# A change to a kernel

A Trainium2 kernel in raw Bass. Each change is traced through the code before it is run; then its result is given, and at the end why.

## The inputs

From the reference program:

~~~python
D_MODEL = 2048
BATCH = 1
SEQ = 256
DEPTH = 2
N_A_LAYERS = max(DEPTH // 2, 1)
N_B_LAYERS = DEPTH - N_A_LAYERS
SSM_EXPAND = 2
D_INNER = SSM_EXPAND * D_MODEL
SSM_HEAD_DIM = 64
SSM_HEADS = D_INNER // SSM_HEAD_DIM
SSM_GROUPS = 8
D_STATE = 128
D_CONV = 4
CHUNK = 128
GN = SSM_GROUPS * D_STATE
CONV_DIM = D_INNER + 2 * GN
D_IN_PROJ = D_INNER + CONV_DIM + SSM_HEADS
ATT_HEAD_DIM = 64
ATT_HEADS = D_MODEL // ATT_HEAD_DIM
KV_HEADS = 4
Q_PER_KV = ATT_HEADS // KV_HEADS
Q_WIDTH = ATT_HEADS * ATT_HEAD_DIM
KV_WIDTH = KV_HEADS * ATT_HEAD_DIM
WINDOW = 128
ROT_DIM = ATT_HEAD_DIM // 4
ROPE_THETA = 500000.0
ALPHA = (2.0 * DEPTH) ** 0.25
BETA = (8.0 * DEPTH) ** -0.25
EPS = 1e-5
DEPTH_2 = 1
N_MIXERS = 2
GRID_W = 64
NA_HEADS = 16
NA_HEAD_DIM = D_MODEL // NA_HEADS
WIN_H = 8
WIN_W = 16
ML_PROJ_FACTOR = 2
ML_INNER = ML_PROJ_FACTOR * D_MODEL
ML_HEADS = 4
ML_HEAD_DIM = ML_INNER // ML_HEADS
ML_QKV_BLOCK = 4
ML_CONV_K = 4
ML_CHUNK = 64
MLP_HIDDEN = 4 * D_MODEL
def setup_inputs(seed=0):
    out = dict(first_inputs(seed))
    for name, value in second_inputs(seed + 1).items():
        if name != "x":
            out[name + "_2"] = value
    return out
def setup_inputs(seed=0):
    import zlib
    import numpy as np
    out = dict(_drawn_inputs(seed))
    spreads = {}
    factors = {'a_conv_b': 5.252,
     'a_norm_w': 7.383,
     'kv_b': 8.0,
     'b_q_bias': 8.0,
     'b_sinks': 8.0,
     'norm_mix_2': 7.775,
     'norm_mlp_2': 9.415,
     'na_q_gain_2': 8.0,
     'na_k_gain_2': 8.0,
     'na_rel_bias_2': 2.903}
    for name, (base, spread) in spreads.items():
        noise = np.random.default_rng([zlib.crc32(name.encode()), seed]).standard_normal(out[name].shape)
        drawn = base * np.exp(spread * noise) if base else spread * noise
        out[name] = __import__('jax').numpy.asarray(drawn.astype(out[name].dtype))
    for name, factor in factors.items():
        out[name] = (out[name] * factor).astype(out[name].dtype)
    return out
~~~

## The kernel

This version passes the check below. Parts that the changes do not touch are left out, as marked.

~~~python
import numpy as np
import concourse.bass as bass
from concourse import mybir
from concourse.alu_op_type import AluOpType as ALU
from contextlib import ExitStack
F32 = mybir.dt.float32
F32R = mybir.dt.float32r
I32 = mybir.dt.int32
ACT = mybir.ActivationFunctionType
AX = mybir.AxisListType
P = 128
T = 256
D = 2048
GROUPS = 8
# ... lines 15 to 32 left out
    before = np.where(i[None, :] <= i[:, None], 0.0, NEG)
# ... lines 34 to 47 left out
    def __init__(self, stage, n, src, first, nk, feat=False, apart=None):
        self.stage, self.n, self.src, self.first, self.nk, self.feat, self.apart = stage, n, src, first, nk, feat, apart
        self.rows = 4 if feat else 2
        self.tiles = nk // self.rows
def plan():
    units, slots = [], []
    def unit(*args, **kw):
        units.append(Unit(*args, **kw))
        return [(len(units) - 1, j) for j in range(units[-1].tiles)]
    def held_back(a, b, *others):
        for part in (a[:-2], b[:-2], a[-2:], b[-2:], *others):
            slots.extend(part)
    def woven(a, b):
        for pair in zip(a, b):
            slots.extend(pair)
    def features(stage, n, src):
        return unit(stage, n, src, 4 * n, 16, feat=True)
    for g in range(GROUPS):
        a, b, c = (features("in", 3 * g + m, "w_in") for m in range(3))
        if g == 0:
            woven(a, b)
        else:
            slots.extend(a + b)
        slots.extend(c)
        slots.extend(unit("z", g, "w_z", 8 * g, 16))
    held_back(*[unit("ao", n, "w_ao", 16 * n, 32, apart="end" if n == 3 else None) for n in range(4)])
# ... lines 74 to 81 stand in the diff
    for n in range(4):
        slots.extend(unit("k2", n, "w_qkv", 32 + 16 * n, 16))
        slots.extend(unit("q2", n, "w_qkv", 40 + 16 * n, 16))
    slots.extend(unit("v2", 3, "w_qkv", 24, 16))
    held_back(*[unit("o", n, "w_o", 8 * n, 16) for n in range(4)])
    for half in range(2):
        for n in range(8):
            slots.extend(unit("w1", 8 * half + n, "w_1", 8 * (8 * half + n), 16))
        held_back(*[unit("w2", 4 * half + n, "w_2", 64 * half + 16 * n, 32, apart="end" if half and n == 3 else None) for n in range(4)])
    visits = []
    i = 0
    while i < len(slots):
        u, j = slots[i]
        n = units[u].tiles
        for _ in range(PAUSES.get((units[u].stage, units[u].n, j), 0)):
# ... lines 97 to 129 left out
def marks(units, slots, visits):
    last = {}
# ... lines 132 to 139 left out
    for n, at in enumerate(sorted(set(last.values()))):
        count[at] = n + 1
    for key, at in last.items():
# ... lines 143 to 150 left out
def feed(slots, visits):
    n = len(slots)
    out = [([], [], []) for _ in visits]
    sync, high, low = out[0]
# ... lines 155 to 157 left out
    def advance(orders, done, reach, limit=None):
        sync, high, low = orders
# ... lines 160 to 182 left out
UNITS, SLOTS, VISITS = plan()
MARK, USED, END, AT, HALF = marks(UNITS, SLOTS, VISITS)
FEED = feed(SLOTS, VISITS)
INDEX = {(x.stage, x.n): u for u, x in enumerate(UNITS)}
ASIDE = [SLOTS.index((INDEX[stage, 0], 2)) for stage in ("kv", "v2")]
ORDER = [(g, n) for g in range(GROUPS) for n in ("B", "C", "x0", "x1", "x2", "x3")]
def ended(stage, n, half=1):
    return AT[INDEX[stage, n], half]
# ... lines 191 to 197 left out
TURNED = turned_tiles()
TURNED_AT = {(k, t): n + 1 for n, (ks, ts) in enumerate(TURNED) for k in ks for t in ts}
SEMS = ("act", "dve",
        "second", "high", "low", "aside", "weights", "x_high", "x_low",
        "par", "cst", "wd", "wd_high", "wd_low", "cwb",
        "ones", "dt_raw", "dt_in", "dt_e", "dt_al", "dt", "dt_t", "dt_tok", "da", "cum_ps", "cum_sb", "decs", "cum_out", "cum_in",
        "part", "sum", "ev", "conv", "tanh", "made", "z_tanh", "z_made", "row_turned", "row_stored", "row_loaded", "cb_ps", "cb", "x_turned", "x_stored", "x_loaded", "xc", "dec", "mm", "y_ps", "ysum", "gated", "sq", "ssum", "ms", "rr", "rr_ps", "yn",
# ... lines 205 to 211 stand in the diff
class Waits:
    def __init__(self, eng, own=None):
        self.eng, self.mine, self.seen, self.told = eng, own, {}, 0
    def wait_ge(self, sem, n):
        if self.seen.get(sem.name, 0) < n:
            self.eng.wait_ge(sem, n)
            self.seen[sem.name] = n
    def own(self, instruction):
        instruction.then_inc(self.mine, 1)
        self.told += 1
        return self.told
# ... lines 223 to 238 left out
def build(nc, a):
    ctx = ExitStack()
    with ctx:
        S = {name: ctx.enter_context(nc.semaphore("s_" + name)) for name in SEMS}
# ... lines 243 to 247 left out
        class Region:
            def __init__(self, at, n):
                self.at, self.end = at, at + n
            def __call__(self, name, shape, dt=F32):
                n = -(-4 * int(np.prod(shape[1:])) // 32) * 32
                t = nc.alloc_sbuf_tensor_at(name, shape, dt, offset=base + self.at, align_bytes=32)
                self.at += n
                assert self.at <= self.end, (name, self.at, self.end)
                return t
        ps = ctx.enter_context(nc.psum_tensor("ps", [P, 8, 512], F32))
# ... lines 258 to 262 left out
        XT, YT = ring.end, ring.end + 32768
# ... lines 264 to 267 left out
        area = Region(XT, 32768)
# ... lines 269 to 301 left out
        scratch = nc.dram_tensor("scratch", [64, T], F32).ap()
        x1_way = nc.dram_tensor("x1_way", [T, D], F32).ap()
        x_way = nc.dram_tensor("x_way", [GROUPS, P, 1024], F32).ap()
        z_way = nc.dram_tensor("z_way", [GROUPS, P, 1024], F32).ap()
        x_squares = Region(YT + 61440, 4096)("x_squares", [P, 1024])
        x_rows = Region(YT + 28672, 4096)("x_rows", [P, 2, 512])
        area = Region(YT, 65536)
        yhi = area("yhi", [P, 32, T], F32R)
        ylo = area("ylo", [P, 32, T], F32R)
        area = Region(REST, RESTN)
        lngb = area("lngb", [P, 2, D])
        att = Region(REST, 16384)
        vt = area("vt", [P, 2, 256])
        lnt = Region(area.at, 8192)("lnt", [P, 4, 512])
# ... lines 316 to 322 stand in the diff
        ghi = area("ghi", [P, 16, T], F32R)
        glo = area("glo", [P, 16, T], F32R)
        ot = area("ot", [P, 16, T])
        qt = area("qt", [P, 2, 512])
        qT = area("qT", [P, 4, T])
# ... lines 328 to 331 left out
        p_squares = [Region(YT + at, 3072)(f"p_squares{i}", [P, 768]) for i, at in enumerate((12288, 28672))]
        p_way = nc.dram_tensor("p_way", [16, P, 768], F32).ap()
        area = Region(REST, RESTN)
# ... lines 335 to 341 left out
        k_way = nc.dram_tensor("k_way", [4 + QUERIES_BY_DRAM, P, 1024], F32).ap()
        area = Region(YT, 65536)
# ... lines 344 to 349 left out
        area = Region(YT, 65536)
        hhi = area("hhi", [P, 32, T], F32R)
        hlo = area("hlo", [P, 32, T], F32R)
        area = Region(REST, 12288)
# ... lines 354 to 359 left out
        h_way = nc.dram_tensor("h_way", [16, P, 1024], F32).ap()
# ... lines 361 to 384 left out
        def banks(u):
            return (0, 1) if u % 2 == 0 else (2, 3)
# ... lines 387 to 433 left out
        def sync_program(eng):
            w = Waits(eng)
            side = Side()
            def fetch(kind, i, n):
# ... lines 438 to 442 left out
                if i >= NL:
                    w.wait_ge(S["weights"], USED[i - NL])
# ... lines 445 to 457 left out
            def turned_weights(Q, pr):
# ... lines 459 to 464 left out
                blocks = p_way[n, :, :].rearrange("(i b) (c x) -> c b i x", i=4, c=4)
                for c in range(4):
                    eng.dma_start(pts[pr][32 * c:32 * c + 32, :, :, :, :].rearrange("p i m k a -> p i (m k a)"), blocks[c]).then_inc(S[f"p_loaded{pr}"], 16)
                yield
            def turned_keys(n, queries):
# ... lines 470 to 475 left out
                blocks = k_way[m, :, :].rearrange("(i b) (c x) -> c b i x", i=4, c=4)
                for c in range(4):
                    eng.dma_start(k_rows[32 * c:32 * c + 32, :, :, :, :].rearrange("p i t h a -> p i (t h a)"), blocks[c]).then_inc(S["k_loaded"], 16)
                yield
            def turned_hidden(U):
# ... lines 481 to 485 left out
                blocks = h_way[U, :, :].rearrange("(i a) (c x) -> c a i x", i=4, c=4)
                for c in range(4):
                    eng.dma_start(h_rows[32 * c:32 * c + 32, :, :], blocks[c]).then_inc(S["h_loaded"], 16)
# ... lines 489 to 511 left out
        def gpsimd_program(eng):
            w = Waits(eng)
            def lows_aside(layer):
                i = ASIDE[layer]
                w.wait_ge(S["high"], high_at(i))
                eng.tensor_tensor(wlo[:, i % NL, 0:512], raw[:, i % NL, 0:512], whi[:, i % NH, 0:512].bitcast(F32), ALU.subtract).then_inc(S["aside"], 1)
                for n in range(3):
# ... lines 519 to 522 left out
                    eng.tensor_tensor(xlo[:, o[0], o[1]], lnt[:, at % 4, 0:P * len(ks)].rearrange("p (k t) -> p k t", k=len(ks)),
                                      xhi[:, o[0], o[1]].bitcast(F32), ALU.subtract).then_inc(S["ln_low"], 1)
# ... lines 525 to 529 left out
            for g in range(GROUPS):
# ... lines 531 to 534 left out
                eng.dma_start(x_way[g, :, :], x_squares[:, :]).then_inc(S["x_stored"], 16)
                w.wait_ge(S["x_stored"], 16 * (g + 1))
                w.wait_ge(S["xc"], 4 * g)
                blocks = x_way[g, :, :].rearrange("(i a) (t c x) -> c a t i x", i=4, t=2, c=4)
                for c in range(4):
                    eng.dma_start(x_rows[32 * c:32 * c + 32, :, :].rearrange("p t (i x) -> p t i x", i=4), blocks[c]).then_inc(S["x_loaded"], 16)
                w.wait_ge(S["row_turned"], g + 1)
                eng.dma_start(z_way[g, :, :], x_squares[:, :]).then_inc(S["row_stored"], 16)
                w.wait_ge(S["row_stored"], 16 * (g + 1))
                w.wait_ge(S["gated"], 4 * g)
                blocks = z_way[g, :, :].rearrange("(i a) (c x) -> c a i x", i=4, c=4)
                for c in range(4):
                    eng.dma_start(z_rows[32 * c:32 * c + 32, :, :], blocks[c]).then_inc(S["row_loaded"], 16)
            w.wait_ge(S["gated"], 4 * GROUPS)
# ... lines 549 to 559 left out
            w.wait_ge(S["affine"], 8)
            for n in range(4):
                c = slice(512 * n, 512 * n + 512)
                for row in range(2):
                    eng.dma_start(x1_way[:, c].rearrange("(c t r) d -> r c t d", t=2, r=2)[row], res[64 * row:64 * row + 64, :, c]).then_inc(S["x1_out"], 16)
# ... lines 565 to 570 stand in the diff
            lows_aside(1)
            w.wait_ge(S["v2"], 2)
            eng.memset(pt2[:, :, :], 0.0).then_inc(S["zeros"], 1)
            for n in range(4):
                if n > 1:
# ... lines 576 to 584 stand in the diff
                    eng.dma_start(x3_rows[n % 2][32 * c:32 * c + 32, :, :], blocks[c]).then_inc(S["row_loaded"], 16)
        def scalar_program(eng):
            w = Waits(eng, S["act"])
            own, mine = w.own, S["act"]
            side = Side()
            def act(func, out, x, **kw):
                return eng.activation(out, x, func, **kw)
            def copy(out, x, **kw):
                return eng.activation(out, x, ACT.Copy, **kw)
            def high(kind, i, n):
                if kind == "x":
                    k = slice(i, i + n)
                    w.wait_ge(s_x[chunk(i)], 16)
                    copy(xhi[:, k, :], xraw[:, k, :]).then_inc(S["x_high"], 1)
# ... lines 599 to 601 left out
                if i >= NH:
                    w.wait_ge(S["weights"], USED[i - NH])
                copy(whi[:, i % NH, c], raw[:, i % NL, c]).then_inc(S["high"], 1)
            def time_steps():
                w.wait_ge(S["wd"], 16)
                copy(wdhl[:, :, 0, :], wd[:, :, :]).then_inc(S["wd_high"], 1)
# ... lines 608 to 612 left out
                act(ACT.Exp, e1, e1, scale=-1.0).then_inc(S["dt_e"], 1)
                w.wait_ge(S["par"], 16)
                act(ACT.Exp, al, R("alog", rows=64)).then_inc(S["dt_al"], 1)
            def copy_others(u, out, columns=False):
                w.wait_ge(S["weights"], END[u, 0])
                w.wait_ge(S["weights"], END[u, 1])
                others = main_and_rest(u)[1]
                if columns:
                    return copy(in_columns(out), by_columns(others))
                return copy(out, others)
            def in_proj(n):
                yield
                w.wait_ge(S["conv"], 2 * (n - 1))
                copy_others(INDEX["in", n], sums[:, n % 2, :, :]).then_inc(S["part"], 1)
                yield 2
                w.wait_ge(S["sum"], n + 1)
                for b, (g, x) in enumerate(blocks_of[n]):
                    if x[0] == "x":
                        w.wait_ge(S["ysum"], 4 * (g - 2) + int(x[1]) + 1)
                        w.wait_ge(S["row_turned"], g)
# ... lines 633 to 636 left out
                    act(ACT.Identity, place(g, x), sums[:, n % 2, b, :], bias=shift, scale=t[3]).then_inc(S["ev"], 1)
                yield 3
                for b, x in enumerate(blocks_of[n]):
                    w.wait_ge(S["made"], 2 * (n - 1) + b + 1)
                    w.wait_ge(S["conv"], 2 * n + b + 1)
                    act(ACT.Tanh, th[:, b, :], place(*x)).then_inc(S["tanh"], 1)
            def gate_values(g):
# ... lines 644 to 646 left out
                for t in range(2):
                    w.wait_ge(S["weights"], END[u, t])
                    act(ACT.Tanh, gate_of(g)[:, t, :], ps[:, banks(u)[t], :], scale=0.5).then_inc(S["z_tanh"], 1)
                yield
            def scan(g):
                for h in range(8):
# ... lines 653 to 663 left out
                    act(ACT.Exp, dec[:, h % 2, :].rearrange("p (b q) -> p b q", b=3)[:, 0:3:2, :],
                        arg[:, h % 2, :].rearrange("p (b q) -> p b q", b=2), scale=-1.0).then_inc(S["dec"], 1)
# ... lines 666 to 673 left out
                for j in range(4):
                    w.wait_ge(S["yn"], 4 * g + j + 1)
                    copy(yhi[:, 4 * g + j, :], y2[:, j, :]).then_inc(S["y_high"], 1)
            def turned(layer, n):
                at = 11 * layer + n
                ks, tiles = TURNED[n]
                width = P * len(tiles)
                buf, bank = lnt[:, at % 4, :], ps[:, 4 + at % 4, :]
# ... lines 682 to 687 left out
                for j, k in enumerate(ks):
                    scale, shift = (R("g0", k), R("b0", k)) if layer == 0 else (gm[:, k:k + 1], bm[:, k:k + 1])
                    last = act(ACT.Identity, buf[:, j * width:j * width + width], bank[:, j * width:j * width + width], scale=scale, bias=shift)
                last.then_inc(S["ln_ev"], 1)
# ... lines 692 to 714 left out
            def keys():
                yield 7
                for half in range(2):
                    w.wait_ge(S["kt_ps"], half + 1)
                    copy(kt[:, 2 * half:2 * half + 2, :], ps[:, 4 + half, :].rearrange("p (h t) -> p h t", h=2)).then_inc(S["kt"], 1)
                    yield
            def queries(g):
                w.wait_ge(S["sc_ps"], 8 * g)
                for half in range(2):
                    w.wait_ge(S["qt_ps"], 2 * g + half + 1)
                    copy(qT[:, 2 * half:2 * half + 2, :], ps[:, 4 + half, :].rearrange("p (j t) -> p j t", j=2), scale=0.125).then_inc(S["qt"], 1)
                yield
            def quad(Q):
# ... lines 728 to 733 left out
                        x = sms[:, (4 * Q + i) % 8, r]
                        act(ACT.Exp, x, x, bias=nm[:, i, t:t + 1], accum_out=ss[:, i, t:t + 1]).then_inc(S["ex"], 1)
                    if i in (1, 2):
                        yield
                yield 7
# ... lines 739 to 755 stand in the diff
                for t in range(2):
                    w.wait_ge(S["weights"], END[u, t])
                    act(ACT.Identity, v2[:, t, 512 * n:512 * n + 512], ps[:, banks(u)[t], :], scale=r1[:, t:t + 1]).then_inc(S["v2"], 1)
                yield
            def head_norm(m):
                u = INDEX[("k2", "q2")[m % 2], m // 2]
                yield
                w.wait_ge(S["squares"], 8)
                for t in range(2):
                    for h in range(4):
                        c = 4 * t + h
                        w.wait_ge(S["weights"], END[u, t])
                        w.wait_ge(S["hsq"], 8 * m + c)
                        act(ACT.Square, junk[:, 0:P], ps[:, banks(u)[t], h * P:h * P + P], accum_out=hs[:, c:c + 1]).then_inc(S["hsq"], 1)
# ... lines 770 to 773 left out
                for t in range(2):
                    for h in range(4):
                        c = 4 * t + h
                        act(ACT.Identity, kq[:, m % 2, t, h * P:h * P + P], ps[:, banks(u)[t], h * P:h * P + P], scale=hr[:, c:c + 1]).then_inc(S["hn"], 1)
                    yield 1 if t == 0 else 6 if m % 2 == 0 else 7 if by_dram else 3
                w.wait_ge(S["s2_ps"], 4 * (m // 2))
                for half in range(2):
                    if m % 2 == 0:
                        w.wait_ge(S["r1"], 3)
                        w.wait_ge(S["k_loaded"], 64 * (m + 1))
                        act(ACT.Identity, kT2[:, :, half * P:half * P + P].rearrange("p h (i a) -> p h i a", i=4), k_rows[:, :, half, :, :].rearrange("p i h a -> p h i a"), scale=gqk).then_inc(S["kq_t"], 1)
                    elif by_dram:
                        w.wait_ge(S["k_loaded"], 64 * (m + 1))
                        copy(qT2[:, :, half * P:half * P + P].rearrange("p h (i a) -> p h i a", i=4), k_rows[:, :, half, :, :].rearrange("p i h a -> p h i a")).then_inc(S["kq_t"], 1)
                    else:
                        w.wait_ge(S["kq_ps"], half + 1)
                        o = ps[:, 4 + half, :]
                        copy(qT2[:, 2 * half:2 * half + 2, :], o.rearrange("p (j t) -> p j t", j=2)).then_inc(S["kq_t"], 1)
            def near(n):
# ... lines 793 to 802 left out
                def turned_to(pr):
# ... lines 804 to 809 left out
                    copy(o[:, :, 2 * KEYS - P:2 * KEYS], x[:, :, 1, :]).then_inc(S["p2"], 1)
                def part(m):
# ... lines 812 to 814 left out
                    copy(hi, both).then_inc(S["o_high"], 1)
# ... lines 816 to 823 left out
            def into_x(n):
                if n < BY_DRAM:
                    yield 9
                    w.wait_ge(S["x3_scaled"], n + 1)
                    for t in range(2):
                        copy(x3_columns(xhi, n, t), x3_turned_rows(n, t)).then_inc(S["x3_high"], 2)
                    return
                yield 3
                for half in range(2):
                    w.wait_ge(S["x3_ps"], 2 * (n - BY_DRAM) + half + 1)
                    for i in range(2):
                        k = 4 * n + 2 * half + i
                        act(ACT.Identity, xhi[:, k, :], ps[:, 4 + (2 * n + half) % 4, i * T:i * T + T], scale=R("mlp", k)).then_inc(S["x3_high"], 1)
# ... lines 837 to 840 left out
            def hidden(U):
# ... lines 842 to 844 left out
                for t in range(2):
                    w.wait_ge(S["weights"], END[u, t])
                    act(ACT.Relu, rl[:, t, :], ps[:, banks(u)[t], :]).then_inc(S["relu"], 1)
                yield 9
                if U >= 8:
                    w.wait_ge(S["weights"], END[INDEX["w2", 3], 1])
                w.wait_ge(S["h_loaded"], 64 * (U + 1))
                copy(hidden_columns(hhi, U), h_rows[:, :, :].rearrange("p i (m b) -> p m i b", m=8)).then_inc(S["h_high"], 1)
# ... lines 853 to 855 left out
            for g in range(GROUPS):
                side.at(scan_at(g) + 2, scan(g))
                side.at(ended("z", g), gate_values(g))
            side.at(ended("ao", 3, 0), layer_norm(0))
            side.at(ended("kv", 0), keys())
            for g in range(4):
# ... lines 862 to 868 stand in the diff
                side.at(values_at(n), values(n))
            for n in range(4):
                side.at(ended("k2", n), head_norm(2 * n))
                side.at(ended("q2", n), head_norm(2 * n + 1))
# ... lines 873 to 879 left out
            for v, orders in enumerate(FEED):
                for order in orders[1]:
                    high(*order)
                side.turn(v)
            side.rest(len(VISITS) - 1)
        def vector_program(eng):
# ... lines 886 to 888 left out
            def tt(op, out, x, y):
                return eng.tensor_tensor(out, x, y, op)
# ... lines 891 to 894 left out
            def stt(out, x, s, op, y, op2):
                return eng.scalar_tensor_tensor(out, x, s, y, op, op2)
            def low(kind, i, n):
                if kind == "x":
                    k = slice(i, i + n)
                    w.wait_ge(S["x_high"], chunk(i) + 1)
                    tt(ALU.subtract, xlo[:, k, :], xraw[:, k, :], xhi[:, k, :].bitcast(F32)).then_inc(S["x_low"], 1)
                    return
                c = slice(512, 1024) if i in ASIDE else halves(i)[n or 0]
                w.wait_ge(S["high"], high_at(i, n))
                tt(ALU.subtract, wlo[:, i % NL, c], raw[:, i % NL, c], whi[:, i % NH, c].bitcast(F32)).then_inc(S["low"], 1)
# ... lines 906 to 918 left out
            def time_steps():
                w.wait_ge(S["wd_high"], 1)
                tt(ALU.subtract, wdhl[:, :, 1, :], wd[:, :, :], wdhl[:, :, 0, :].bitcast(F32)).then_inc(S["wd_low"], 1)
# ... lines 922 to 951 left out
                stt(dt, p, 2.0, ALU.mult, mx, ALU.add).then_inc(S["dt"], 1)
# ... lines 953 to 966 left out
                tt(ALU.subtract, decs[:, 2, :], ps[:, 7, T + 128:T + 192], decs[:, 0, :]).then_inc(S["decs"], 1)
# ... lines 968 to 1037 left out
            def add_parts(u, out, columns=False):
                main = main_and_rest(u)[0]
                if columns:
                    return tt(ALU.add, in_columns(out), by_columns(main), in_columns(out))
                return tt(ALU.add, out, main, out)
            def in_proj(n):
                yield 2 if n else 1
                w.wait_ge(S["part"], n + 1)
                add_parts(INDEX["in", n], sums[:, n % 2, :, :]).then_inc(S["sum"], 1)
                yield 2 if n else 3
                last = {}
                for s in (1, 2, 3):
                    for b in range(2):
# ... lines 1051 to 1054 left out
                        w.wait_ge(mine, last.get(b, 0))
# ... lines 1056 to 1063 left out
                for b, x in enumerate(blocks_of[n]):
# ... lines 1065 to 1067 left out
                    stt(z, th[:, b, :], 1.0, ALU.add, z, ALU.mult).then_inc(S["made"], 1)
            def scan(g):
# ... lines 1070 to 1072 left out
                w.wait_ge(S["row_stored"], 16 * g)
                eng.transpose(x_squares[:, :].rearrange("p (c j b) -> p j c b", c=8, j=4), X[:, :, :].rearrange("p j (c a) -> p j c a", c=8)).then_inc(S["x_turned"], 1)
# ... lines 1075 to 1099 left out
                for j in range(4):
                    stt(y2[:, j, :], X[:, j, :], R("d", 4 * g + j), ALU.mult, ps[:, 4 + j // 2, (j % 2) * T:(j % 2) * T + T], ALU.add).then_inc(S["ysum"], 1)
                    if j % 2 == 1:
                        yield
                for j in range(4):
                    w.wait_ge(S["row_loaded"], 64 * (g + 1))
# ... lines 1106 to 1127 left out
                for j in range(4):
# ... lines 1129 to 1131 left out
                    stt(y2[:, j, :], y2[:, j, :], cwb[:, 272 + 4 * g + j:273 + 4 * g + j], ALU.mult, ps[:, 7, 0:T], ALU.mult).then_inc(S["yn"], 1)
# ... lines 1133 to 1135 left out
                for j in range(4):
                    k = 4 * g + j
                    w.wait_ge(S["y_high"], k + 1)
                    tt(ALU.subtract, ylo[:, k, :], y2[:, j, :], yhi[:, k, :].bitcast(F32)).then_inc(S["y_low"], 1)
                    if j == 1:
                        yield
            def gate_values(g):
# ... lines 1143 to 1145 left out
                for t in range(2):
                    w.wait_ge(S["z_tanh"], 2 * g + t + 1)
                    stt(z[:, t, :], z[:, t, :], 1.0, ALU.add, ps[:, banks(u)[t], :], ALU.mult).then_inc(S["z_made"], 1)
# ... lines 1149 to 1151 left out
                eng.transpose(x_squares[:, :].rearrange("p (c j t b) -> p t j c b", c=4, j=4, t=2),
                              z.rearrange("p t (j c a) -> p t j c a", j=4, c=4)).then_inc(S["row_turned"], 1)
                yield
            def residual(layer, n, t):
# ... lines 1156 to 1161 left out
                w.wait_ge(S["weights"], END[u, t])
                stt(res[:, t, c], res[:, t, c], ALPHA, ALU.mult, ps[:, banks(u)[t], :], ALU.add).then_inc(S["res"], 1)
# ... lines 1164 to 1181 left out
            def centre(c, t, q):
                r = slice(512 * c, 512 * c + 512)
                w.wait_ge(mine, q)
                ts2(res[:, t, r], res[:, t, r], mv[:, t, 0:1], ALU.subtract, rs[t], ALU.mult).then_inc(S["centred"], 1)
            def ln_low(layer, n):
                at = 11 * layer + n
                ks, tiles = TURNED[n]
# ... lines 1189 to 1233 left out
            def mean_square(part):
                w.wait_ge(S["squares"], part)
# ... lines 1236 to 1238 left out
            def scale_of_x2():
# ... lines 1240 to 1244 left out
                stt(r1m, r1, 1.0 / P, ALU.mult, r1, ALU.mult).then_inc(S["r1"], 1)
                stt(gqk, R("qg"), 128.0 ** -0.5, ALU.mult, R("kg"), ALU.mult).then_inc(S["r1"], 1)
# ... lines 1247 to 1257 left out
            def keys():
# ... lines 1259 to 1262 left out
                for t in range(2):
                    b = banks(u)[t]
                    w.wait_ge(S["weights"], END[u, t])
# ... lines 1266 to 1272 left out
            def queries(g):
# ... lines 1274 to 1277 left out
                for t in range(2):
                    w.wait_ge(S["weights"], END[u, t])
                    tt(ALU.add, qt[:, t, :], ps[:, banks(u)[t], :], qb[:, g % 2, :]).then_inc(S["qadd"], 1)
# ... lines 1281 to 1283 left out
            def quad(Q):
# ... lines 1285 to 1306 left out
                for pr in range(2):
                    c = slice(2 * pr, 2 * pr + 2)
# ... lines 1309 to 1317 left out
                            ts(x, x, rd[:, i, t:t + 1], ALU.mult).then_inc(S["pn"], 1)
                    H = 4 * Q + 2 * pr
                    w.wait_ge(S["pn"], 2 * H + 4)
                    w.wait_ge(S[f"p_stored{pr}"], 16 * Q)
                    eng.transpose(p_squares[pr][:, :].rearrange("p (c n b) -> p n c b", c=4, n=6),
# ... lines 1323 to 1343 stand in the diff
                tt(ALU.mult, gm, par[:, 372:388], mix).then_inc(S["cols"], 1)
                tt(ALU.mult, bm, par[:, 388:404], mix).then_inc(S["cols"], 1)
                yield
            def head_norm(m):
# ... lines 1348 to 1369 left out
            def near(n):
# ... lines 1371 to 1403 left out
                for m in (0, 2):
# ... lines 1405 to 1407 left out
                    tt(ALU.subtract, lo, both, hi.bitcast(F32)).then_inc(S["o_low"], 1)
                    yield
            def into_x(n):
                u = INDEX["o", n]
                c = slice(512 * n, 512 * n + 512)
                yield
                for t in range(2):
                    w.wait_ge(S["affine"], 8 + 2 * n + t + 1)
                    w.wait_ge(S["squares"], 2 * n + t + 1)
                    w.wait_ge(S["weights"], END[u, t])
                    tt(ALU.add, res[:, t, c], res[:, t, c], ps[:, banks(u)[t], :]).then_inc(S["x3r"], 1)
                if n < BY_DRAM:
# ... lines 1420 to 1430 stand in the diff
                    yield 2
                    for t in range(2):
                        w.wait_ge(S["x3_high"], 4 * n + 2 * t + 2)
                        tt(ALU.subtract, x3_columns(xlo, n, t), x3_turned_rows(n, t), x3_columns(xhi, n, t).bitcast(F32)).then_inc(S["x3_low"], 2)
                    return
                yield 2
                for half in range(2):
                    for i in range(2):
                        k = 4 * n + 2 * half + i
                        w.wait_ge(S["x3_high"], 4 * n + 2 * half + 2)
                        stt(xlo[:, k, :], ps[:, 4 + (2 * n + half) % 4, i * T:i * T + T], R("mlp", k), ALU.mult,
                            xhi[:, k, :].bitcast(F32), ALU.subtract).then_inc(S["x3_low"], 1)
            def hidden(U):
# ... lines 1444 to 1454 left out
                tt(ALU.subtract, hidden_columns(hlo, U), h_rows[:, :, :].rearrange("p i (m b) -> p m i b", m=8),
                   hidden_columns(hhi, U).bitcast(F32)).then_inc(S["h_low"], 1)
            def out_of(n, *tiles):
                u = INDEX["w2", n]
                c = slice(512 * (n % 4), 512 * (n % 4) + 512)
                if n < 7:
                    yield
# ... lines 1462 to 1468 stand in the diff
                    w.wait_ge(S["x3r"], 2 * (n % 4) + t + 1)
                    w.wait_ge(S["squares"], 8 + 2 * (n % 4) + t + 1)
                    w.wait_ge(S["weights"], END[u, t])
                    stt(res[:, t, c], ps[:, banks(u)[t], :], r2[:, t:t + 1], ALU.mult, res[:, t, c], ALU.add).then_inc(S["w2r"], 1)
                yield
            def out_last():
                w.wait_ge(S["weights"], HALF)
                stt(res[:, 1, 1536:2048], ps[:, banks(INDEX["w2", 7])[1], :], r2[:, 1:2], ALU.mult, res[:, 1, 1536:2048], ALU.add).then_inc(S["w2r"], 1)
                w.wait_ge(S["w2r"], 16)
                w.wait_ge(S["weights"], END[INDEX["w2", 7], 1])
                stt(res[:, 1, 1792:2048], ps[:, 4, 0:256], r2[:, 1:2], ALU.mult, res[:, 1, 1792:2048], ALU.add).then_inc(S["w2r"], 1)
# ... lines 1480 to 1485 left out
            for g in range(GROUPS):
                side.at(scan_at(g), scan(g))
                side.at(ended("z", g), gate_values(g))
            for layer, stage in enumerate(("ao", "bo")):
                for n in range(3):
                    side.at(ended(stage, n), add_done(layer, n))
                side.at(ended(stage, 3, 0), layer_norm_first(layer))
                side.at(ended(stage, 3), layer_norm(layer))
            side.at(ended("kv", 0), keys())
            for g in range(4):
# ... lines 1496 to 1502 stand in the diff
            for n in range(4):
                side.at(ended("k2", n), head_norm(2 * n))
                side.at(ended("k2", n) + 7, turned_keys(n, 0))
                if n < QUERIES_BY_DRAM:
# ... lines 1507 to 1528 left out
        def tensor_program(eng):
            w = Waits(eng)
            side = Side()
            def mul(out, x, y, start=True, stop=True):
                return eng.matmul(out, x, y, start=start, stop=stop, skip_group_check=True)
            def flip(out, x):
                return eng.transpose(out, x, ident if x.shape[0] == P else cst[0:x.shape[0], 0:x.shape[0]])
            def wait_for_banks(u):
# ... lines 1537 to 1540 left out
                if x.stage == "in":
                    w.wait_ge(S["sum"], n + 1)
                elif x.stage == "z":
                    w.wait_ge(S["z_made"], 2 * n + 2)
                elif x.stage in ("ao", "bo"):
                    w.wait_ge(S["res"], 8 * (x.stage == "bo") + 2 * n + 2)
                elif x.stage == "kv":
                    w.wait_ge(S["kv"], 4)
# ... lines 1549 to 1555 stand in the diff
                    w.wait_ge(S["hn"], 16 * n + 8 + 8 * (x.stage == "q2"))
                elif x.stage == "o":
                    w.wait_ge(S["x3r"], 2 * n + 2)
                elif x.stage == "w1":
                    w.wait_ge(S["relu"], 2 * n + 2)
                else:
                    w.wait_ge(S["w2r"], 2 * n + 2)
            def factor(x, k, tiles, part):
                high = part == 0
                if x.stage in ("in", "z"):
                    w.wait_ge(S["x_high" if high else "x_low"], chunk(k) + 1)
                    return (xhi, xlo)[part]
                if x.stage == "ao":
                    w.wait_ge(S["y_high" if high else "y_low"], k + 1)
                    return (yhi, ylo)[part]
                if x.stage in ("kv", "q", "gate", "v2", "k2", "q2"):
                    at = max(TURNED_AT[k, t] for t in tiles)
# ... lines 1573 to 1579 stand in the diff
                    return (ohi, olo)[part]
                if x.stage == "w1":
                    w.wait_ge(S["x3_high" if high else "x3_low"], k // 4 * 4 + 4 if k < 4 * BY_DRAM else k + 1)
                    return (xhi, xlo)[part]
                w.wait_ge(S["h_high" if high else "h_low"], 8 * (x.n // 4) + k // 4 + 1)
                return (hhi, hlo)[part]
            def weight(i, k, part):
                rows = UNITS[SLOTS[i][0]].rows
                c = slice(k % rows * (1024 // rows), (k % rows + 1) * (1024 // rows))
                if part == 0:
                    w.wait_ge(S["high"], high_at(i, c.start // 512))
# ... lines 1591 to 1594 left out
                return whi[:, i % NH, c] if part == 0 else wlo[:, i % NL, c]
            opened = set()
            def product(v, m, i, k, x, p):
                u = SLOTS[i][0]
                unit = UNITS[u]
                if u not in opened:
                    wait_for_banks(u)
                    opened.add(u)
                last = k == unit.nk - 1 and p == (3 if unit.feat and i >= 8 else 2 if p < 10 else 15 if p > 12 else 12)
                if unit.feat:
                    left = weight(i, k, p == 2)[:, x * P:x * P + P]
                    bank = ps[:, banks(u)[x], :]
                    if p == 3:
                        factor(unit, k, (0, 1), 0)
                        factor(unit, k, (0, 1), 1)
                        q = mul(bank, left, xhl[:, k, :, :].rearrange("p s t -> p (s t)"), start=k == 0, stop=False)
                    else:
                        right = factor(unit, k, (0, 1), p == 1)[:, k, :]
                        q = mul(bank[:, 0:T] if p == 0 else bank[:, T:2 * T], left, right, start=k == 0 and p == 0, stop=last)
# ... lines 1614 to 1623 stand in the diff
            def time_steps():
                w.wait_ge(S["wd_low"], 1)
                w.wait_ge(S["x_low"], 5)
                for k in range(16):
                    mul(ps[:, 7, 0:T], wdhl[:, k, :, :].rearrange("p s h -> p (s h)"), xhi[:, k, :], start=k == 0, stop=False)
                    q = mul(ps[0:64, 7, 0:T], wdhl[:, k, 0, :], xlo[:, k, :], start=False, stop=k == 15)
# ... lines 1630 to 1645 left out
                mul(ps[:, 7, T + 128:T + 192], ones[:, :], da_tok[:, 0, :]).then_inc(S["cum_ps"], 1)
            def scan(g):
# ... lines 1648 to 1651 left out
                mul(ps[:, 4, T:384], Bm[:, P:T], Cm[:, P:T]).then_inc(S["cb_ps"], 1)
# ... lines 1653 to 1681 left out
            def turned(layer, n):
                at = 11 * layer + n
                ks, tiles = TURNED[n]
# ... lines 1685 to 1712 left out
            def queries(g):
# ... lines 1714 to 1716 left out
                else:
                    w.wait_ge(S["sm"], 8 * g - 2)
                    w.wait_ge(S["ot"], 2 * g - 2)
# ... lines 1720 to 1725 left out
            def quad(Q):
# ... lines 1727 to 1731 left out
                if Q > 2:
                    w.wait_ge(S["ot"], Q - 2)
# ... lines 1734 to 1743 left out
                if Q:
                    w.wait_ge(S["ot"], Q)
# ... lines 1746 to 1845 left out
def tiles(w, cols=512):
    k, n = w.shape
    deep = 1024 // cols
    t = w.reshape(k // (deep * P), deep, P, n // cols, cols).transpose(3, 0, 2, 1, 4)
    return np.ascontiguousarray(t).reshape(-1, P, 1024)
def features(v):
    v = np.asarray(v)
    t = v.reshape(v.shape[:-1] + (-1, P))
    return np.moveaxis(t, (-1, -2), (0, 1))
def lay_out(x, positions, ln_g, ln_b, a_w_in, a_conv_w, a_conv_b, a_dt_bias, a_log, a_d, a_norm_w, a_w_out, kv_w, kv_b, b_w_in, b_q_bias, b_sinks, b_w_out,
# ... lines 1856 to 1872 left out
    put("conv_w", features(np.asarray(a_conv_w)[0]))
    put("conv_b", features(np.asarray(a_conv_b)[0]))
    put("d", features(np.repeat(np.asarray(a_d)[0], 64)))
    put("norm_w", features(np.asarray(a_norm_w)[0]))
    put("mix", features(np.asarray(norm_mix_2)[0]))
    put("mlp", features(np.asarray(norm_mlp_2)[0]))
    for n in range(2):
        put(f"g{n}", features(np.asarray(ln_g)[n]))
        put(f"b{n}", features(np.asarray(ln_b)[n]))
    put("qg", np.asarray(na_q_gain_2)[0])
    put("kg", np.asarray(na_k_gain_2)[0])
    put("dtb", np.asarray(a_dt_bias)[0], 64)
    put("alog", np.asarray(a_log)[0], 64)
    d["par"] = p
# ... lines 1887 to 1893 stand in the diff
    for n in range(4):
        cols += [w[:, D + 512 * n:D + 512 * n + 512], w[:, 512 * n:512 * n + 512]]
    d["w_qkv"] = tiles(np.concatenate(cols, 1))
    d["w_o"] = tiles(np.asarray(na_w_o_2)[0])
    d["w_1"] = tiles(np.asarray(mlp_w1_2)[0])
    w = np.asarray(mlp_w2_2)[0]
    d["w_2"] = np.concatenate([tiles(w[0:4096]), tiles(w[4096:])], 0)
# ... lines 1901 to 1926 left out
~~~

## The check

Each version is built for the chip and then run in the instruction-level simulator with its race detector on. The run must end, and the outputs must be finite and agree with the reference within bounds. A version can fail by a data race, a semaphore race, a deadlock, NaN or inf, wrong values, a read of memory that it has not written, or a refusal by the build. The simulator fills memory that was never written with NaN and refuses most reads of bytes that still belong to an earlier tile. The race detector takes semaphore waits and drains, with what follows from them, as order. Queue order serves between TensorE's matmuls and transposes, except in the row-tile case below; on another engine it does not order a compute instruction's write after an earlier compute instruction's read, whatever the distance. It also counts as data races, when nothing orders them, two engines on one PSUM bank and 32-partition quadrant, reads included; two matmuls from different row tiles of one tiling mode into one bank and quadrant; and two Pool instructions in which different Q7 cores both read or both write the same 16 partitions, the cores being counted from each operand's start partition. A wait on an engine's compute instruction covers its earlier compute instructions. Most reads of SBUF or PSUM bytes last written under another tensor's name are refused, padding included.

## Change 1, to the kernel above

~~~diff
--- before.py
+++ after.py
@@ -74,8 +74,8 @@
     slots.extend(unit("kv", 0, "w_kv", 0, 16, apart="start"))
     for n in range(4):
         slots.extend(unit("q", n, "w_bi", 8 * n, 16))
-    for n in range(8):
-        slots.extend(features("gate", n, "w_gate"))
+    for n in range(4):
+        slots.extend(unit("gate", n, "w_gate", 8 * n, 16))
     held_back(*[unit("bo", n, "w_bo", 8 * n, 16, apart="end" if n == 3 else None) for n in range(4)])
     for n in range(3):
         slots.extend(unit("v2", n, "w_qkv", 8 * n, 16, apart=None if n else "start"))
@@ -205,7 +205,7 @@
         "y_high", "y_low",
         "xres", "x1_out", "x1_in", "gb", "kvb", "res", "centred", "ln_ps", "ln_ev", "ln_high", "ln_low", "affine", "cols", "pos", "rope",
         "kv", "krows", "kt_ps", "kt", "qb0", "qb1", "qadd", "roped", "qt_ps", "qt", "sc_ps", "sm", "es", "e_es", "ex", "pn", "p_turned", "p_stored0", "p_stored1", "p_loaded0", "p_loaded1", "o_ps", "ot",
-        "gpart", "gsum", "g_tanh", "g_z", "g_high", "g_low",
+        "g_tanh", "g_made", "g_z", "g_high", "g_low",
         "squares", "r1", "r2", "v2", "zeros", "bias0", "bias1", "hsq", "hr", "hn", "kq_ps", "kq_t", "k_turned", "k_stored", "k_loaded", "s2_ps", "s2", "nm2", "ex2", "pn2", "p2_ps", "p2", "edges", "o2_ps",
         "o_high", "o_low", "x3r", "x3_scaled", "x3_ps", "x3_high", "x3_low",
         "relu", "h_turned", "h_stored", "h_loaded", "h_high", "h_low", "w2r", "out")
@@ -316,7 +316,10 @@
         kt = Region(area.at, 4096)("kt", [P, 4, T])
         area.at += 8192
         kvb = area("kvb", [P, 544])
-        gate = Region(area.at, 8192)("gate", [P, 2, 2, 512])
+        gate = Region(area.at, 4096)("gate", [P, 2, 512])
+        gate_squares = Region(area.at + 4096, 4096)("gate_squares", [P, 1024])
+        gate_rows = Region(area.at + 4096, 4096)("gate_rows", [P, 4, 256])
+        gate_way = nc.dram_tensor("gate_way", [4, P, 1024], F32).ap()
         krows = area("krows", [P, 2, 4, 128])
         rope_s = area("rope_s", [P, 4, 2, 64])
         area = Region(YT, 65536)
@@ -565,6 +568,13 @@
                 w.wait_ge(S["x1_out"], 32 * (n + 1))
                 eng.dma_start(res[:, :, c], x1_way[:, c].rearrange("(t p) d -> p t d", t=2)).then_inc(S["x1_in"], 16)
                 w.wait_ge(S["x1_in"], 16 * (n + 1))
+            for n in range(4):
+                w.wait_ge(S["row_turned"], GROUPS + n + 1)
+                eng.dma_start(gate_way[n, :, :], gate_squares[:, :]).then_inc(S["row_stored"], 16)
+                w.wait_ge(S["row_stored"], 16 * (GROUPS + n + 1))
+                blocks = gate_way[n, :, :].rearrange("(i a) (c x) -> c a i x", i=4, c=4)
+                for c in range(4):
+                    eng.dma_start(gate_rows[32 * c:32 * c + 32, :, :], blocks[c]).then_inc(S["row_loaded"], 16)
             w.wait_ge(S["ot"], 8)
             for n, name in enumerate(("ln_g", "ln_b")):
                 eng.dma_start(lngb[:, n, :], a[name][1, :].partition_broadcast(P)).then_inc(S["gb"], 16)
@@ -576,9 +586,9 @@
                     w.wait_ge(S["s2"], 4 * (n - 2) + 4)
                 eng.dma_start(bias[:, n % 2, :, :].rearrange("p h k -> p (h k)"), a["bias"][n, :, :]).then_inc(S[f"bias{n % 2}"], 16)
             for n in range(BY_DRAM):
-                w.wait_ge(S["row_turned"], GROUPS + n + 1)
+                w.wait_ge(S["row_turned"], GROUPS + 4 + n + 1)
                 eng.dma_start(x3_way[n, :, :], x3_squares[:, :]).then_inc(S["row_stored"], 16)
-                w.wait_ge(S["row_stored"], 16 * (GROUPS + n + 1))
+                w.wait_ge(S["row_stored"], 16 * (GROUPS + 4 + n + 1))
                 w.wait_ge(S["x3_low"], 4 * (n - 1))
                 blocks = x3_way[n, :, :].rearrange("(i a) (c x) -> c a i x", i=4, c=4)
                 for c in range(4):
@@ -739,17 +749,17 @@
                 w.wait_ge(S["o_ps"], 2 * Q + 2)
                 copy(in_columns(ot[:, 2 * Q:2 * Q + 2, :]), by_columns(ps[:, 4, :].rearrange("p (k t) -> p k t", k=2))).then_inc(S["ot"], 1)
             def gates(n):
+                u = INDEX["gate", n]
                 yield
                 w.wait_ge(S["roped"], 5)
-                w.wait_ge(S["g_low"], n - 1)
-                copy_others(INDEX["gate", n], gate[:, n % 2, 0, :].rearrange("p (k t) -> p k t", k=2), columns=True).then_inc(S["gpart"], 1)
-                yield 2
-                w.wait_ge(S["gsum"], n + 1)
-                act(ACT.Tanh, gate[:, n % 2, 1, :], gate[:, n % 2, 0, :], scale=0.5).then_inc(S["g_tanh"], 1)
-                yield 2
+                w.wait_ge(S["row_turned"], GROUPS + n)
+                for t in range(2):
+                    w.wait_ge(S["weights"], END[u, t])
+                    act(ACT.Tanh, gate[:, t, :], ps[:, banks(u)[t], :], scale=0.5).then_inc(S["g_tanh"], 1)
+                yield 8
                 w.wait_ge(S["g_z"], n + 1)
-                w.wait_ge(S["p_stored0"], 16 * 8 if n > 5 else 0)
-                copy(ghi[:, 2 * n:2 * n + 2, :], gate[:, n % 2, 0, :].rearrange("p (k t) -> p k t", k=2)).then_inc(S["g_high"], 1)
+                w.wait_ge(S["p_stored0"], 16 * 8 if n == 3 else 0)
+                act(ACT.Identity, ghi[:, 4 * n:4 * n + 4, :], ot[:, 4 * n:4 * n + 4, :], scale=0.5).then_inc(S["g_high"], 1)
             def values(n):
                 u = INDEX["v2", n]
                 w.wait_ge(S["r1"], 1)
@@ -862,7 +872,7 @@
                 side.at(quad_at(2 * g) - 1, queries(g))
             for Q in range(8):
                 side.at(quad_at(Q), quad(Q))
-            for n in range(8):
+            for n in range(4):
                 side.at(ended("gate", n), gates(n))
             side.at(ended("bo", 3, 0), layer_norm(1))
             for n in range(4):
@@ -1323,21 +1333,27 @@
                                   sms[:, H % 8:H % 8 + 2, :].rearrange("p m (k c a) -> p (m k) c a", k=3, c=4)).then_inc(S["p_turned"], 1)
                     yield 2
             def gates(n):
-                k, gz = 2 * n, gate[:, n % 2, 0, :]
-                yield 2
-                w.wait_ge(S["gpart"], n + 1)
-                add_parts(INDEX["gate", n], gz.rearrange("p (k t) -> p k t", k=2), columns=True).then_inc(S["gsum"], 1)
-                yield 2
-                w.wait_ge(S["gsum"], n + 1)
-                w.wait_ge(S["g_tanh"], n + 1)
-                q = own(stt(gz, gate[:, n % 2, 1, :], 1.0, ALU.add, gz, ALU.mult))
-                w.wait_ge(mine, q)
-                w.wait_ge(S["ot"], n + 1)
-                stt(gz, gz, 0.5, ALU.mult, ot[:, k:k + 2, :].rearrange("p k t -> p (k t)"), ALU.mult).then_inc(S["g_z"], 1)
-                yield 2
-                w.wait_ge(S["p_stored1"], 16 * 8 if n > 5 else 0)
+                u = INDEX["gate", n]
+                yield 2
+                for t in range(2):
+                    w.wait_ge(S["g_tanh"], 2 * n + t + 1)
+                    stt(gate[:, t, :], gate[:, t, :], 1.0, ALU.add, ps[:, banks(u)[t], :], ALU.mult).then_inc(S["g_made"], 1)
+                w.wait_ge(S["g_made"], 2 * n + 2)
+                w.wait_ge(S["g_z"], n)
+                eng.transpose(gate_squares[:, :].rearrange("p (c j t b) -> p t j c b", c=4, j=4, t=2),
+                              gate[:, :, :].rearrange("p t (j c a) -> p t j c a", j=4, c=4)).then_inc(S["row_turned"], 1)
+                yield 6
+                w.wait_ge(S["row_loaded"], 64 * (GROUPS + n + 1))
+                w.wait_ge(S["ot"], 2 * n + 2)
+                for j in range(4):
+                    y = ot[:, 4 * n + j, :].rearrange("p (b t i) -> p t i b", t=2, i=4)
+                    q = tt(ALU.mult, y, y, gate_rows[:, :, :].rearrange("p i (j t b) -> p j t i b", j=4, t=2)[:, j])
+                q.then_inc(S["g_z"], 1)
+                yield 2
+                w.wait_ge(S["p_stored1"], 16 * 8 if n == 3 else 0)
                 w.wait_ge(S["g_high"], n + 1)
-                tt(ALU.subtract, glo[:, k:k + 2, :], gz.rearrange("p (k t) -> p k t", k=2), ghi[:, k:k + 2, :].bitcast(F32)).then_inc(S["g_low"], 1)
+                stt(glo[:, 4 * n:4 * n + 4, :].rearrange("p k t -> p (k t)"), ot[:, 4 * n:4 * n + 4, :].rearrange("p k t -> p (k t)"), 0.5, ALU.mult,
+                    ghi[:, 4 * n:4 * n + 4, :].bitcast(F32).rearrange("p k t -> p (k t)"), ALU.subtract).then_inc(S["g_low"], 1)
             def second_norm_columns():
                 mix = par[:, 304:320]
                 w.wait_ge(S["par"], 16)
@@ -1420,11 +1436,11 @@
                     yield
                     x = x3_rows[n % 2][:, :, :]
                     w.wait_ge(S["x3r"], 2 * n + 2)
-                    w.wait_ge(S["row_stored"], 16 * (GROUPS + n))
+                    w.wait_ge(S["row_stored"], 16 * (GROUPS + 4 + n))
                     eng.transpose(x3_squares[:, :].rearrange("p (c j t b) -> p t j c b", c=4, j=4, t=2),
                                   res[:, :, c].rearrange("p t (j c a) -> p t j c a", j=4, c=4)).then_inc(S["row_turned"], 1)
                     yield 6
-                    w.wait_ge(S["row_loaded"], 64 * (GROUPS + n + 1))
+                    w.wait_ge(S["row_loaded"], 64 * (GROUPS + 4 + n + 1))
                     scales = par[:, PAR["mlp"][0] + 4 * n:PAR["mlp"][0] + 4 * n + 4]
                     tt(ALU.mult, x.rearrange("p i (j m) -> p i j m", j=4), x.rearrange("p i (j m) -> p i j m", j=4),
                        scales.unsqueeze(1).unsqueeze(3).to_broadcast([P, 4, 4, 64])).then_inc(S["x3_scaled"], 1)
@@ -1462,7 +1478,7 @@
                 for t in tiles:
                     w.wait_ge(S["r2"], 1)
                     if n % 4 < BY_DRAM:
-                        w.wait_ge(S["row_turned"], GROUPS + n % 4 + 1)
+                        w.wait_ge(S["row_turned"], GROUPS + 4 + n % 4 + 1)
                     else:
                         w.wait_ge(S["x3_ps"], 2 * (n % 4 - BY_DRAM) + 2)
                     w.wait_ge(S["w2r"], 2 * (n - 4) + t + 1)
@@ -1496,7 +1512,7 @@
                 side.at(ended("q", g), queries(g))
             for Q in range(8):
                 side.at(quad_at(Q), quad(Q))
-            for n in range(8):
+            for n in range(4):
                 side.at(ended("gate", n), gates(n))
             side.at(quad_at(7) + 5, second_norm_columns())
             side.at(ended("bo", 3) + 17, scale_of_x2())
@@ -1549,7 +1565,7 @@
                 elif x.stage == "q":
                     w.wait_ge(S["qadd"], 2 * n + 2)
                 elif x.stage == "gate":
-                    w.wait_ge(S["gsum"], n + 1)
+                    w.wait_ge(S["g_made"], 2 * n + 2)
                 elif x.stage == "v2":
                     w.wait_ge(S["v2"], 2 * n + 2)
                 elif x.stage in ("k2", "q2"):
@@ -1573,7 +1589,7 @@
                     w.wait_ge(S["ln_high" if high else "ln_low"], at + (11 if x.stage in ("v2", "k2", "q2") else 0))
                     return (xhi, xlo)[part]
                 if x.stage == "bo":
-                    w.wait_ge(S["g_high" if high else "g_low"], k // 2 + 1)
+                    w.wait_ge(S["g_high" if high else "g_low"], k // 4 + 1)
                     return (ghi, glo)[part]
                 if x.stage == "o":
                     w.wait_ge(S["o_high" if high else "o_low"], k // 2 + 1)
@@ -1614,10 +1630,12 @@
                 else:
                     part = p if p < 10 else (p - 10) % 3
                     c = slice(0, 512) if p < 10 else slice(0, 256) if p < 13 else slice(256, 512)
-                    left = factor(unit, k, (x,), part == 2)
+                    every_second = unit.stage == "gate"
+                    tokens = slice(x, T, 2) if every_second else slice(x * P, x * P + P)
+                    left = factor(unit, k, (0, 1) if every_second else (x,), part == 2)
                     right = weight(i, k, part == 1)
                     bank = ps[:, 4, 0:256] if p > 12 else ps[:, banks(u)[x], c]
-                    q = mul(bank, left[:, k, x * P:x * P + P], right[:, c], start=(u, x) not in opened or p == 13 and k == unit.nk - 2, stop=last)
+                    q = mul(bank, left[:, k, tokens], right[:, c], start=(u, x) not in opened or p == 13 and k == unit.nk - 2, stop=last)
                     opened.add((u, x))
                 if (v, m) in MARK:
                     q.then_inc(S["weights"], 1)
@@ -1887,7 +1905,7 @@
     d["w_ao"] = tiles(np.asarray(a_w_out)[0])
     d["w_kv"] = tiles(np.asarray(kv_w))
     w = np.asarray(b_w_in)[0]
-    d["w_bi"], d["w_gate"] = tiles(w[:, 0:D]), tiles(w[:, D:], 256)
+    d["w_bi"], d["w_gate"] = tiles(w[:, 0:D]), tiles(w[:, D:])
     d["w_bo"] = tiles(np.asarray(b_w_out)[0])
     w = np.asarray(na_w_qkv_2)[0]
     cols = [w[:, 2 * D:]]
~~~

### Trace

1. The diff, in order.
- `plan`: gate goes from 8 feature units of 4 tiles to 4 token units of 8 tiles, 32 slots either way.
- `SEMS`: drops `gpart`, `gsum`; adds `g_made`.
- Buffers: `gate` [P,2,512] at area.at; `gate_squares` and `gate_rows` both at +4096; `gate_way` in DRAM.
- Pool: four store and load rounds on `row_turned`, `row_stored`, `row_loaded`, before the `ot` 8 wait; the x3 rounds count 4 further.
- Scalar `gates`: Tanh from PSUM, later `ghi` from `ot` with scale 0.5. Vector `gates`: `stt` from PSUM, transpose, in-place product into `ot`, then `glo`.
- x3 waits and the `out_of` wait are raised by 4. Registrations become `range(4)`.
- Tensor: bank release on `g_made`, `bo` factor on k // 4, and stationary columns `slice(x, T, 2)` for gate.
- Host: `w_gate` tiled 512 wide.

2. Weights and unit indices. 512-wide `tiles` gives 16/2 = 8 blocks per column group and 4 groups, 32 in all; unit n starts at 8n, so n=3 reads 24..31. Four fewer units leave the parity of `banks(u)` unchanged for every later unit. The slot count is also unchanged, so positions after gate hold.

3. Is the token order right? Bank x row p is token 2p+x. With p = 32i+b, `gate[p,t,f]` is natural token 64i+2b+t. The 32x32 transpose puts partition 32i+a, column (c,j,t,b) = feature 128j+32c+a. `blocks[c]` is [a 32, i 4, x 256], which lands in `gate_rows[32c+a, i, (j t b)]`, so partition 32c+a is the feature inside tile j, as `ot` needs.
The product addresses `ot` as `(b t i)`, index 8b+4t+i. What order has `ot`? It is written by `in_columns`, whose body is left out. The residual written by "(c t r) d -> r c t d" puts natural token 128t+64r+c at row 4c+2t+r. That is 4·column + grid row, with 64 columns. For token 64i+2b+t the grid row is i and the column 2b+t, giving 8b+4t+i. It is the same index, and the removed gate code also used `columns=True`. First token 0 goes to 0; token 65 (i=1,b=0,t=1) to 5; token 255 (i=3,b=31,t=1) to 255.

4. Arithmetic: the transposed value is (tanh(z/2)+1)·z, multiplied into `ot`. `ghi` is the rounded 0.5·ot and `glo` is 0.5·ot − ghi. The factor 0.5 enters once in each, as before.

5. Operand rules. The product's operands are [P,2,4,32] on both sides, three free dims. The transpose has the shape of the z one. `stt` takes one PSUM input. The SBUF pairs all start at partition 0. The stationary operand steps by 2 elements within the partition. `ghi` as an F32R output of Identity matches `xhi` in `into_x`. Nothing illegal appears.

6. PSUM banks. Scalar waits `END[u, t]`, reads the bank and raises `g_tanh` to 2n+t+1; Vector waits that value, reads the same bank and raises `g_made`. While Vector reads bank t=0, Scalar reads bank t=1, a different bank. The tensor reuse waits `g_made` 2n+2: 2 for n=0, 8 for n=3. This covers Scalar's reads through `g_tanh`. No pair is left unordered.

7. The `gate` tile. Tanh of n overwrites what transpose n−1 reads; Scalar waits `row_turned` ≥ 8+n. At n=0 that is 8, from the z rounds; at n=3 it is 11. The transpose waits `g_made` 2n+2, which closes Vector's own read after write; queue order would not have closed it.

8. `gate_squares` and `gate_rows` are the same bytes. Could the load overwrite the square while it is being stored? Pool waits `row_stored` 16(8+n+1), 144 at n=0, then loads. Could transpose n+1 overwrite rows still being read? It waits `g_z` n+1, raised on the last of four products, covering the earlier three. Names: the DMA reads squares last written as squares, and Vector reads rows after `row_loaded` 64(9+n), 576 at n=0 and 768 at n=3. Four DMAs of 16 per round agree with that. The `gate_way` read follows the full store count.

9. Older contents: `gate` lies over `krows`, the upper half over `rope_s` and 2048 bytes beyond. The old 8192-byte tile had the same extent. Scalar waits `roped` 5 before the first Tanh, and Vector's transpose follows `g_tanh`, so the ropes' reads precede the write by semaphore. Scalar has waited `kt_ps`, so the key flips are past as well.

10. `ot` counts: tiles 4n..4n+3 come from quads 2n and 2n+1, so 2n+2 is exact; n=3 gives 8. Is the in-place product ordered with later readers? Scalar waits `g_z` n+1. Vector's `glo` waits `g_high` n+1, which follows `g_z`. `p_squares0` at YT+12288 is ghi tiles 12..14, and YT+28672 is glo tiles 12..14, touched only at n=3; both waits for 128 are kept on exactly that trip.

11. Can Vector block itself? Take E = end of gate n and 8 visits per unit (the visit builder is partly left out, pauses only lengthen this). Products of n are issued at E+8, transpose n+1 at E+10, so `g_z` n+1 is queued ahead of its wait. Scalar's Tanh n+1 and ghi n both fall at E+9, and neither needs the other. `glo` n falls at E+10. For `bo`, held-back order runs 12 slots before k=12; `g_low` 4 is issued at E3+10, before E3+13. k=8..11 at E3+5 and E3+6 needs `g_low` 3, issued at E3+2. The old `ot` waits: 2 at slot 12, 8 at slot 36; new: 2 at 16, 8 at 40. They are never earlier.

12. Pool in front of the gate loop waits `affine` 8 and `x1_out`. Vector at gate 0 + 8 waits for Pool. Would the first norm's affine work be queued later than that? Its lines are left out; kv and q put 40 slots between layer 0's norm and gate. The loop ahead of `ot` 8 needs only `row_turned`, so `lngb` is delayed, not blocked.

13. Moved counters: x3 store waits 12+n+1, its load the same round, the Vector waits 16(12+n) and 64(12+n+1), and `out_of` 12+n%4+1. All agree with eight z rounds plus four gate rounds. `bo` k=15 waits 4, the last value of `g_high` and `g_low`. No printed line still waits on the old totals; unseen lines may, and nothing printed shows one.

14. Weighing: no printed line gives a fault. The riskiest new access is the transpose into bytes that alias `gate_rows`, closed by `w.wait_ge(S["g_z"], n)` together with Pool's `row_stored` wait. What remains is the unseen schedule of step 12 and `in_columns`. The forecast is that the version should pass; a deadlock would be the next likeliest outcome.

Verdict before the run: it passes the check (chance of passing: 77 in 100).

### Result

The version passed the check.

## Why change 1 passed

A near version failed with a data race:

~~~text
RaceCondition: Single-core race (core 0)
WRITE(x_squares_90) without proper synchronization with prior op READ(pt1_112) which is PE instruction #4034, but this WRITE is only synchronized with PE instructions through #4017.
Prior Instruction I-15151 :  PE Matmult wait:S[s_p_loaded1]>=256 out=[dt.float32@ps_set+2304:[[4096, 64], [1, 256]]] in=[dt.float32@pt1_112_set:[[768, 128], [32, 2], [192, 4], [1, 32]], dt.float32@vt_95_set+64:[[512, 128], [1, 64]]] start_tensor_calc=True stop_tensor_calc=False tile_size=(128, 64) tile_position=(0, 0) 
[cut]
~~~

From that version to this one:

~~~diff
--- before.py
+++ after.py
@@ -318,4 +318,5 @@
         kvb = area("kvb", [P, 544])
         gate = Region(area.at, 4096)("gate", [P, 2, 512])
+        gate_squares = Region(area.at + 4096, 4096)("gate_squares", [P, 1024])
         gate_rows = Region(area.at + 4096, 4096)("gate_rows", [P, 4, 256])
         gate_way = nc.dram_tensor("gate_way", [4, P, 1024], F32).ap()
@@ -570,7 +571,6 @@
             for n in range(4):
                 w.wait_ge(S["row_turned"], GROUPS + n + 1)
-                eng.dma_start(gate_way[n, :, :], x_squares[:, :]).then_inc(S["row_stored"], 16)
+                eng.dma_start(gate_way[n, :, :], gate_squares[:, :]).then_inc(S["row_stored"], 16)
                 w.wait_ge(S["row_stored"], 16 * (GROUPS + n + 1))
-                w.wait_ge(S["g_z"], n)
                 blocks = gate_way[n, :, :].rearrange("(i a) (c x) -> c a i x", i=4, c=4)
                 for c in range(4):
@@ -1340,6 +1340,6 @@
                     stt(gate[:, t, :], gate[:, t, :], 1.0, ALU.add, ps[:, banks(u)[t], :], ALU.mult).then_inc(S["g_made"], 1)
                 w.wait_ge(S["g_made"], 2 * n + 2)
-                w.wait_ge(S["row_stored"], 16 * (GROUPS + n))
-                eng.transpose(x_squares[:, :].rearrange("p (c j t b) -> p t j c b", c=4, j=4, t=2),
+                w.wait_ge(S["g_z"], n)
+                eng.transpose(gate_squares[:, :].rearrange("p (c j t b) -> p t j c b", c=4, j=4, t=2),
                               gate[:, :, :].rearrange("p t (j c a) -> p t j c a", j=4, c=4)).then_inc(S["row_turned"], 1)
                 yield 6
~~~

The easiest place to break was where the turned gate block lies while the quads still run beside the gate units. In this version the transpose writes `gate_squares`, at `area.at + 4096`, inside the extent of the old 8192-byte `gate`. Its lower 2048 bytes lie over `rope_s`, whose use is over by `w.wait_ge(S["roped"], 5)`, which Scalar waits before the Tanh that Vector's transpose follows.

The near version wrote `x_squares`, at YT + 61440, instead. Its message names a WRITE of `x_squares_90` against PE matmult #4034 reading `pt1_112`, ordered with PE only through #4017. That matmult waits `s_p_loaded1` >= 256, which is 64·4, so it likely belongs to quad 3. The write is likely gate 0's transpose: its waits were `g_made` and `row_stored`, and neither covers that read of `pt1`. The declaration of `pt1` is not printed; the message implies the overlap.

The new name shares its bytes with `gate_rows`, so `w.wait_ge(S["g_z"], n)` moved ahead of the transpose, and Pool's `row_stored` wait separates store from load. The deciding rule, from the stated check, is that a write must be ordered, by waits or drains with what follows from them, after an earlier read of the same bytes on another engine. The earlier g groups were safe with `x_squares` likely because no quad ran yet.

The trace in hindsight. The forecast was right. Steps 8 and 9 decided it: they closed the aliasing with `gate_rows` and the older contents under `gate_squares`, which is where the near version differs.

One false step, harmless: step 12 says the Pool loop "needs only `row_turned`"; it also waits `row_stored`, 144 at n = 0 and 192 at n = 3, raised by Pool's own stores.

The other counts hold on recount: 576 and 768, `ot` 2 and 8, slots 12 and 36 against 16 and 40.

Steps 3, 11 and 12 rested in part on left-out lines: `in_columns`, the visit builder and the first norm's affine work. The pass settles those doubts for the simulator: neither a deadlock nor wrong values came from them. A chip run is not run.

To carry over. When a staging buffer is reused in a later phase, list every tensor over its bytes with the engines that read or write it then, and find the wait or drain that orders the new write after each such access. Bytes already owned by the same phase need fewer such waits where a wait already in place covers their readers, as `roped` 5 did here.
